# A change to a kernel

A Trainium2 kernel in raw Bass. Each change is traced through the code before it is run; then its result is given, and at the end why.

## The inputs

From the reference program:

~~~python
D_MODEL = 1024
BATCH = 1
SEQ = 512
DEPTH = 2
CHUNK = 64
N_MIXERS = 2
POOL_WINDOWS = (2, 4, 8, 16)
N_POOL_GROUPS = len(POOL_WINDOWS)
POOL_GROUP_DIM = D_MODEL // N_POOL_GROUPS
CONV_WIDTH = 3
D_FF = ((8 * D_MODEL // 3 + 255) // 256) * 256
N_SUB = 3
N_MOD = 3
RMS_EPS = 1e-6
N_POOL_LAYERS = (DEPTH + 1) // 2
N_CONV_LAYERS = DEPTH // 2
DEPTH_2 = 1
GRID_W = 64
CTX_LEN = 256
HEAD_DIM = 128
N_Q_HEADS = 8
N_KV_HEADS = 2
Q_PER_KV = N_Q_HEADS // N_KV_HEADS
Q_BLOCK = 128
ROPE_THETA = 10000.0
GLA_HEADS = 4
GLA_DK = D_MODEL // (2 * GLA_HEADS)
GLA_DV = D_MODEL // GLA_HEADS
GLA_GATE_RANK = 16
GLA_GATE_NORM = 16.0
GLA_CHUNK = 64
D_FF_2 = 4 * D_MODEL
EPS = 1e-6
IN_SIZES = (
    N_KV_HEADS * HEAD_DIM,
    N_KV_HEADS * HEAD_DIM,
    GLA_HEADS * GLA_DK,
    GLA_HEADS * GLA_DV,
    GLA_GATE_RANK,
    GLA_GATE_RANK,
    N_Q_HEADS * HEAD_DIM,
    GLA_HEADS * GLA_DK,
    GLA_HEADS * GLA_DV,
    D_MODEL,
    D_MODEL,
)
N_CTX_GROUPS = 6
def setup_inputs(seed=0):
    out = dict(first_inputs(seed))
    for name, value in second_inputs(seed + 1).items():
        if name != "x":
            out[name + "_2"] = value
    return out
def setup_inputs(seed=0):
    import zlib
    import numpy as np
    out = dict(_drawn_inputs(seed))
    spreads = {}
    factors = {'ctx_2': 3.956,
     'c_ctx_2': 3.236,
     'norm1_2': 8.0,
     'q_norm_2': 8.0,
     'k_norm_2': 8.0,
     'w_gk_fwd_2': 5.098,
     'b_gk_fwd_2': 22.434,
     'w_gk_bwd_2': 4.707,
     'b_gk_bwd_2': 21.472,
     'gla_norm_2': 23.188,
     'norm2_2': 16.267}
    for name, (base, spread) in spreads.items():
        noise = np.random.default_rng([zlib.crc32(name.encode()), seed]).standard_normal(out[name].shape)
        drawn = base * np.exp(spread * noise) if base else spread * noise
        out[name] = jnp.asarray(drawn.astype(out[name].dtype))
    for name, factor in factors.items():
        out[name] = (out[name] * factor).astype(out[name].dtype)
    return out
~~~

## The kernel

This version passes the check below. Parts that the changes do not touch are left out, as marked.

~~~python
from contextlib import ExitStack
import numpy as np
import concourse.bass as bass
from concourse import mybir
P = 128
D = 1024
KD = D // P
T = 512
TC = 256
TA = T + TC
F = 2816
FH = F // P // 2
# ... lines 13 to 15 left out
HD = 128
# ... lines 17 to 20 left out
DV = 256
RANK = 16
CH = 128
NC_ = T // CH
# ... lines 25 to 36 left out
VEC_ROWS = {}
# ... lines 38 to 47 left out
IN_UNITS = FH
OUT_UNITS = KD
FFN_UNITS = 2 * (IN_UNITS + OUT_UNITS)
U_FFN = [0, FFN_UNITS + 1, 2 * FFN_UNITS + 1, 3 * FFN_UNITS + 1 + 16]
U_POOL = FFN_UNITS
U_CONV = 3 * FFN_UNITS + 1
# ... lines 54 to 70 left out
def host_tables():
    ident = np.eye(P, dtype=np.float32)
    half = HD // 2
# ... lines 74 to 98 left out
class At:
    def __init__(self, base, i=None, stride=0):
        self.base, self.i, self.stride = base, i, stride
    def __add__(self, n):
        return At(self.base + n, self.i, self.stride)
    def __sub__(self, n):
        return At(self.base - n, self.i, self.stride)
    @property
    def v(self):
        return self.base if self.i is None else self.i * self.stride + self.base
    def times(self, n):
        return At(self.base * n, self.i, self.stride * n)
    def half(self):
        return At(self.base // 2, self.i, self.stride // 2)
    @property
    def slot(self):
        return self.base % 2
def wait(eng, sem, at):
    assert at.base > 0 or at.i is None
    if at.base > 0:
        eng.wait_ge(sem, at.v)
def at(n):
    return At(n)
# ... lines 122 to 127 left out
def each(eng, count, pre, post, step):
    for n, pairs in spans(count, pre, post):
        if pairs:
            with eng.Fori(0, pairs) as i:
                for s in range(2):
                    step(At(n + s, i, 2))
        else:
            step(At(n))
def build(nc, ins, out):
    ctx_ = ExitStack()
    with ctx_:
# ... lines 139 to 144 left out
        W_RAW = [sb(f"w_raw{s}", [P, FULL]) for s in range(2)]
        W_HI = [sb(f"w_hi{s}", [P, FULL], F32R) for s in range(2)]
        W_LO = [sb(f"w_lo{s}", [P, FULL], F32R) for s in range(2)]
        X = sb("x_res", [P, KD, T])
        H_HI = sb("h_hi", [P, KD, TA], F32R)
        H_LO = sb("h_lo", [P, KD, TA], F32R)
        IDENT = sb("ident", [P, P])
        ONES_D = sb("ones_d", [P, 2])
        ONES = sb("ones", [P, P])
        ONES_HD = sb("ones_hd", [P, 1])
        EPS_C = sb("eps_c", [P, 1])
        VECS = sb("vecs", [P, NVT * P])
        COND = sb("cond", [P, 24])
        MODS = sb("mods", [P, 8 * 24 + 16])
        GAIN = sb("gain", [P, 9 * KD])
        GATE = sb("gate", [P, 8 * KD])
        RSTD4 = sb("rstd4", [P, 8])
        DIAG = sb("diag", [P, 4, P])
# ... lines 163 to 170 left out
        ADA = [view(f"ada{h}", 44 + 6 * h, [P, 1536]) for h in range(2)]
        ACC = view("ada_acc", 56, [P, 3 * D])
        SA = [view(f"silu_a{s}", 68 + 2 * s, [P, T]) for s in range(2)]
        GT = [view(f"g_t{s}", 72 + 2 * s, [P, T]) for s in range(2)]
        ACC_C = view("ada_acc_ctx", 76, [P, 2 * D])
        X_ROWS = view("x_rows", 0, [P, 4, D])
        V_ROWS = view("vec_rows", 16, [P, NVT, P])
        PH = view("pool_h", 0, [P, KD, T])
        PS_A = view("pool_a", 16, [P, 2, T])
        PS_B = view("pool_b", 20, [P, 2, T])
# ... lines 181 to 232 left out
        BANK = [PS[:, b * T:(b + 1) * T] for b in range(8)]
# ... lines 234 to 238 left out
        evac_done = sem("evac_done")
# ... lines 240 to 242 left out
        ada_landed = [sem(f"ada_landed{h}") for h in range(2)]
        ada_used = [sem(f"ada_used{h}") for h in range(2)]
        acc_cleared = sem("acc_cleared")
        mod_summed = sem("mod_summed")
        mod_read = sem("mod_read")
        mod_done = sem("mod_done")
# ... lines 249 to 263 left out
        rb_made = sem("rb_made")
        rstd_made = sem("rstd_made")
        xr_made = sem("xr_made")
        h_made = sem("h_made")
        h_hi_made = sem("h_hi_made")
        h_ready = sem("h_ready")
# ... lines 270 to 285 left out
        (c_landed, c_turned, c_made, csq_made, csq_summed, cms_made, crt_made, crs_made, cdiag_made, crb_made, cxr_made, ch_made, tab2_landed, wgk_zero, wgk_landed, lr_made, z_made, z_out, z_min, z_exp, z_ln, g_made, b_made, kd_arg, kd_e, eb_made, kd_made, qb_made, kdt_t, kdt_made, sp_made, st_made, lv_d, lv_abs, lv_e, lv_q, lv_k, lv_mm, lv_cp, dg_mm, dg_made, o_mm, o_cp, o_sq, o_ms, o_rt, o_rs, o_diag, o_rb, o_xr, o_done, sg_made, tab3_landed, k_raw, k_sq, k_ms, k_rt, k_rs, k_diag, k_rb, k_x, k_rot, k_cos, k_sin, k_made, vs_made, q_sq, q_rot, q_rt, q_rs, q_sc, q_cos, q_sin, q_made, sc_made, mx_made, nb_made, p_exp, p_rr, p_norm, p_t, pt_made, pv_made, at_made, a_hi_made, a_ready, sig_made, y_a, y_g, y_hi_made, y_ready, relu_made, m_hi_made, m_ready, row_t) = (sem(n) for n in ("c_landed", "c_turned", "c_made", "csq_made", "csq_summed", "cms_made", "crt_made", "crs_made", "cdiag_made", "crb_made", "cxr_made", "ch_made", "tab2_landed", "wgk_zero", "wgk_landed", "lr_made", "z_made", "z_out", "z_min", "z_exp", "z_ln", "g_made", "b_made", "kd_arg", "kd_e", "eb_made", "kd_made", "qb_made", "kdt_t", "kdt_made", "sp_made", "st_made", "lv_d", "lv_abs", "lv_e", "lv_q", "lv_k", "lv_mm", "lv_cp", "dg_mm", "dg_made", "o_mm", "o_cp", "o_sq", "o_ms", "o_rt", "o_rs", "o_diag", "o_rb", "o_xr", "o_done", "sg_made", "tab3_landed", "k_raw", "k_sq", "k_ms", "k_rt", "k_rs", "k_diag", "k_rb", "k_x", "k_rot", "k_cos", "k_sin", "k_made", "vs_made", "q_sq", "q_rot", "q_rt", "q_rs", "q_sc", "q_cos", "q_sin", "q_made", "sc_made", "mx_made", "nb_made", "p_exp", "p_rr", "p_norm", "p_t", "pt_made", "pv_made", "at_made", "a_hi_made", "a_ready", "sig_made", "y_a", "y_g", "y_hi_made", "y_ready", "relu_made", "m_hi_made", "m_ready", "row_t"))
# ... lines 287 to 291 left out
            return VECS[:, VEC_ROWS[name][0] + a:VEC_ROWS[name][0] + b]
        def ada_view(g):
            w = ins["ada_w"][g // 3] if g < 6 else ins["w_ada_2"][0]
# ... lines 295 to 300 stand in the diff
        block = ctx_.enter_context(nc.Block())
        @block.sync
        def _(sp):
            sp.dma_start(X_ROWS[:], ins["x"][0].rearrange("(c p) d -> p c d", p=P)).then_inc(in_landed, 16)
            for name, (row, rows) in VEC_ROWS.items():
# ... lines 306 to 310 left out
                while done < rows:
                    r = row + done
                    n = min(rows - done, P - r % P)
                    sp.dma_start(V_ROWS[r % P:r % P + n, r // P, :], src[done:done + n, :]).then_inc(vec_landed, 16)
                    done += n
            sp.dma_start(IDENT[:], ins["t_ident"]).then_inc(tab_landed, 16)
            def unit(u, kt, width, *src):
                wait(sp, lo_done, u - 1)
                dst = W_RAW[u.slot][:, 0:kt * width * len(src)]
                if len(src) == 2:
                    dst = dst.rearrange("p (k g m) -> p k g m", k=kt, g=2)
                    for g in range(2):
                        sp.dma_start(dst[:, :, g, :], src[g]).then_inc(landed[u.slot], 16)
                else:
# ... lines 325 to 363 stand in the diff
            sp.wait_ge(evac_done, U_POOL)
            sp.dma_start(EDGE[:], ins["t_edge"]).then_inc(tab_landed, 16)
            ffn(1)
# ... lines 367 to 369 left out
            each(sp, 8, 0, 0, lambda j: unit(
                j + U_CONV, KD, P, w_cin[:, :, 1, bass.ds(j.times(P).v, P)], w_cin[:, :, 2, bass.ds(j.times(P).v, P)]))
            each(sp, 4, 0, 0, lambda j: unit(
# ... lines 373 to 378 left out
            sp.wait_ge(evac_done, U_LR)
            sp.dma_start(C_ROWS[:], ins["ctx_2"][0].rearrange("(c p) d -> p c d", p=P)).then_inc(c_landed, 16)
            sp.dma_start(MASKS[:], ins["t_masks"]).then_inc(tab2_landed, 16)
            sp.dma_start(KEEP[:], ins["t_keep"]).then_inc(tab2_landed, 16)
# ... lines 383 to 404 left out
            with sp.Fori(1, KD + 1) as i:
                col = lambda c0: bass.ds(At(c0 - P, i, P).v, P)
# ... lines 407 to 421 left out
            for c in range(4):
                sp.wait_ge(out_made, c + 1)
                sp.dma_start(out[c * P:(c + 1) * P, :], X_ROWS[:, c, :]).then_inc(out_sem, 16)
            sp.wait_ge(out_sem, 64)
        @block.gpsimd
        def _(pool):
            nc.gpsimd.memset(ONES[:], 1.0).then_inc(const_ready, 1)
            nc.gpsimd.memset(ONES_D[:, 0:1], 1.0 / D)
            nc.gpsimd.memset(ONES_D[:, 1:2], 1.0 / DV)
# ... lines 431 to 441 stand in the diff
        def _(act):
            def split_hi(u):
                act.wait_ge(landed[u.slot], (u.half().times(32) + 32).v)
# ... lines 445 to 473 stand in the diff
                act.wait_ge(x_turned, k + 1)
# ... lines 475 to 522 stand in the diff
            for k in range(KD):
                act.wait_ge(c_made, k + 1)
                wait(act, csq_summed, at(k - 1))
                nc.scalar.activation(SG[k % 2][:, 0:TC], C_X[:, k, :], ACT.Square).then_inc(csq_made, 1)
            act.wait_ge(cms_made, 1)
            nc.scalar.activation(STAT[:, 0:2], BANK[7][:, 0:2], ACT.Sqrt, bias=EPS_C[:]).then_inc(crt_made, 1)
            for k in range(KD):
                act.wait_ge(ch_made, k + 1)
                nc.scalar.copy(H_HI[:, k, T:TA], SG[k % 2][:, 0:TC]).then_inc(h_hi_made, 1)
# ... lines 532 to 540 left out
            with act.Fori(0, GH_ // 2) as i:
                for s in range(2):
# ... lines 543 to 545 left out
                    for d in range(2):
                        zd = hd.times(2) + (d + 1)
                        bias = VECS[:, bass.ds((hd + VEC_ROWS[("b_gk_fwd_2", "b_gk_bwd_2")[d]][0]).v, 1)]
# ... lines 549 to 616 left out
            with act.Fori(0, KD) as i:
                u = At(U_D, i, 2)
                split_hi(u + 1)
# ... lines 620 to 623 left out
                split_hi(u + 2)
            act.wait_ge(evac_done, U_WO)
            for k in range(KD):
                nc.scalar.copy(H_HI[:, k, 0:T], Y[:, k, :]).then_inc(y_hi_made, 1)
# ... lines 628 to 634 stand in the diff
                    split_hi(u + 1)
                    act.wait_ge(pe_done, (u + 1).v)
                    act.wait_ge(evac_done, u.v)
                    for m in range(2):
                        nc.scalar.activation(SA[m][:], BANK[2 * u.slot + m][:], ACT.Relu).then_inc(relu_made, 1)
                for j in range(4):
                    if not (last and j == 3):
                        split_hi(q.times(8) + (U_MLP + 5 + j))
            with act.Fori(0, 3) as i:
# ... lines 644 to 649 left out
        def _(dve):
            def split_lo(u):
                dve.wait_ge(hi_done, (u + 1).v)
                n = unit_size(u.base)
                nc.vector.tensor_tensor(W_LO[u.slot][:, 0:n], W_RAW[u.slot][:, 0:n],
                                        W_HI[u.slot][:, 0:n].bitcast(F32), ALU.subtract).then_inc(lo_done, 1)
            def ada(g, k):
                for h in range(2):
                    dve.wait_ge(ada_landed[h], ((k + (8 * g + 1)).times(16)).v)
                    if h == 0 and k.base == 0:
                        dve.wait_ge(acc_cleared, g + 1 + (g >= 6))
                    wait(dve, ada_used[h], k + 8 * g)
                    acc = ACC[:, 1536 * h:1536 * (h + 1)]
                    cond = 0 if g < 6 else 8
                    if g == 6:
                        n = 1536 if h == 0 else 512
                        acc_c = ACC_C[:, 1536 * h:1536 * h + n]
                        nc.vector.scalar_tensor_tensor(acc_c, ADA[h][:, 0:n], COND[:, bass.ds((k + 16).v, 1)],
                                                       acc_c, ALU.mult, ALU.add)
                    nc.vector.scalar_tensor_tensor(acc, ADA[h][:], COND[:, bass.ds((k + cond).v, 1)],
                                                   acc, ALU.mult, ALU.add).then_inc(ada_used[h], 1)
            def modulation(g):
                bias = vecs("ada_b", 24 * g, 24 * g + 24) if g < 6 else vecs("b_ada_2", 24 * (g - 6), 24 * (g - 6) + 24)
                gain = vecs("norm_g", 8 * g, 8 * g + 8) if g < 6 else vecs(("norm1_2", "norm2_2")[g - 6], 0, 8)
                dve.wait_ge(mod_summed, g + 1)
                m = MODS[:, 24 * g:24 * g + 24]
                nc.vector.tensor_tensor(m, BANK[7][:, 0:24], bias, ALU.add).then_inc(mod_read, 1)
                if g == 6:
                    nc.vector.tensor_tensor(MODS[:, 192:208], BANK[7][:, 24:40], bias[:, 0:16], ALU.add).then_inc(mod_read, 1)
                dve.wait_ge(mod_read, MOD_READ[g])
                nc.vector.scalar_tensor_tensor(GAIN[:, 8 * g:8 * g + 8], m[:, 8:16], 1.0, gain, ALU.add, ALU.mult).then_inc(mod_done, 1)
                gate = GATE[:, 8 * g:8 * g + 8]
                if g in FFN_NORM:
                    nc.vector.tensor_scalar(gate, m[:, 16:24], 0.5, None, ALU.mult).then_inc(mod_done, 1)
                elif g == 1:
                    nc.vector.tensor_tensor(gate, m[:, 16:24], vecs("pool_scale", 0, 8), ALU.mult).then_inc(mod_done, 1)
                else:
# ... lines 687 to 695 stand in the diff
                    else:
                        dve.wait_ge(sq_summed, KD * r + k)
                        nc.vector.tensor_tensor(SSQ[:], SSQ[:], sq[k % 2][:], ALU.add).then_inc(sq_summed, 1)
            def rstd_diag(r):
                dve.wait_ge(rt_made, r + 1)
                nc.vector.reciprocal(RSTD4[:, 0:4], RSTD4[:, 4:8]).then_inc(rs_made, 1)
# ... lines 702 to 726 stand in the diff
            def add_branch(m, bank, gate):
                mm = bass.ds(m.v, 1)
                x = X[:, mm, :].rearrange("p a t -> p (a t)")
                return nc.vector.scalar_tensor_tensor(x, bank[:], GATE[:, bass.ds((m + 8 * gate).v, 1)], x, ALU.mult, ALU.add)
            def ffn(f):
                for half in range(2):
                    g = FFN_GROUPS[f][half]
                    base = U_FFN[f] + half * (IN_UNITS + OUT_UNITS)
# ... lines 735 to 741 stand in the diff
                        tile = lambda b: b[:, bass.ds(j.v, 1), :].rearrange("p a t -> p (a t)")
# ... lines 743 to 791 stand in the diff
                h = PH[:, 2 * gi:2 * gi + 2, :]
                dve.wait_ge(h_made, KD + 2 * gi + 2)
                src, dst, s = h, PS_A, 1
                while s < w:
                    nc.vector.tensor_tensor(dst[:, :, s:T], src[:, :, s:T], src[:, :, 0:T - s], ALU.add)
                    nc.vector.tensor_copy(dst[:, :, 0:s], src[:, :, 0:s]).then_inc(pool_step, 1)
                    steps += 1
                    dve.wait_ge(pool_step, steps)
                    src, dst = dst, (PS_B if dst is PS_A else PS_A)
# ... lines 801 to 805 left out
                for a in range(2):
                    nc.vector.scalar_tensor_tensor(PH[:, 2 * gi + a, :], src[:, a, :], 1.0 / w, PH[:, 2 * gi + a, :],
                                                   ALU.mult, ALU.subtract).then_inc(pool_mixed, 1)
                for k in (2 * gi, 2 * gi + 1):
# ... lines 810 to 816 stand in the diff
                else:
                    dve.wait_ge(pe_done, U_POOL + 1)
# ... lines 819 to 835 stand in the diff
                dve.wait_ge(evac_done, (u + 1).v)
                cv = CV[:, bass.ds(j.v, 1), :].rearrange("p a t -> p (a t)")
                tap = lambda n: VECS[:, bass.ds((j + (VEC_ROWS["conv_w"][0] + 8 * n)).v, 1)]
                nc.vector.tensor_scalar(cv, uu[:, 0:T], tap(0), None, ALU.mult).then_inc(cv_1, 1)
                dve.wait_ge(cv_1, (j + 1).v)
# ... lines 841 to 847 stand in the diff
                split_lo(u + 1)
                dve.wait_ge(pe_done, (u + 1).v)
                for a in range(2):
                    m = j.times(2) + a
                    tile = lambda b: b[:, bass.ds(m.v, 1), :].rearrange("p a t -> p (a t)")
                    mul = nc.vector.tensor_tensor(GT[a][:], BANK[2 * u.slot + a][:], tile(CV), ALU.mult)
                    mul.then_inc(cz_made, 1)
                    dve.wait_ge(cz_made, (m + 1).v)
                    if a == 1:
                        nc.vector.tensor_copy(tile(Z_HI), GT[a][:]).then_inc(evac_done, 1)
                        dve.wait_ge(evac_done, (u + 1).v)
                    else:
                        nc.vector.tensor_copy(tile(Z_HI), GT[a][:]).then_inc(z_hi_made, 1)
                        dve.wait_ge(z_hi_made, (j + 1).v)
                    nc.vector.tensor_tensor(tile(Z_LO), GT[a][:], tile(Z_HI).bitcast(F32), ALU.subtract).then_inc(z_ready, 1)
            each(dve, 4, 0, 0, b_unit)
# ... lines 864 to 877 stand in the diff
            norm_split(7, 6)
            for k in range(KD):
                dve.wait_ge(csq_made, k + 1)
                if k == 0:
                    nc.vector.tensor_copy(SSQ[:, 0:TC], SG[0][:, 0:TC]).then_inc(csq_summed, 1)
                else:
                    dve.wait_ge(csq_summed, k)
                    nc.vector.tensor_tensor(SSQ[:, 0:TC], SSQ[:, 0:TC], SG[k % 2][:, 0:TC], ALU.add).then_inc(csq_summed, 1)
# ... lines 886 to 888 left out
            for c in range(2):
                nc.vector.tensor_scalar(DIAG[:, c, :], IDENT[:], STAT[:, 2 + c:3 + c], None, ALU.mult).then_inc(cdiag_made, 1)
            dve.wait_ge(crb_made, 1)
            def ctx_lo(k):
                dve.wait_ge(h_hi_made, H_BASE[7] + KD + k + 1)
                nc.vector.tensor_tensor(H_LO[:, k, T:TA], SG[k % 2][:, 0:TC], H_HI[:, k, T:TA].bitcast(F32),
                                        ALU.subtract).then_inc(h_ready, 1)
            for k in range(KD):
                nc.vector.tensor_tensor(GT[k % 2][:, 0:TC], C_X[:, k, :], BANK[6][:, 0:TC], ALU.mult).then_inc(cxr_made, 1)
                dve.wait_ge(cxr_made, k + 1)
                nc.vector.tensor_scalar(SG[k % 2][:, 0:TC], GT[k % 2][:, 0:TC], GAIN[:, 64 + k:65 + k],
                                        MODS[:, 192 + k:193 + k], ALU.mult, ALU.add).then_inc(ch_made, 1)
# ... lines 901 to 911 left out
            def gla_dir(hd, d, pb):
# ... lines 913 to 953 left out
                for n, c in enumerate(order):
                    if n == 0:
                        nc.vector.tensor_copy(ST[d][:, c, :], PS[:, pb * T + 3 * DV:pb * T + 4 * DV]).then_inc(st_made, 1)
                    else:
                        dve.wait_ge(st_made, (s0 + n).v)
                        before = order[n - 1]
                        col = before * CH + (CH - 1 if d == 0 else 0)
# ... lines 961 to 1050 left out
            with dve.Fori(0, NKV) as kv:
                for ui in range(2):
# ... lines 1053 to 1072 left out
                    for m in range(2):
                        a = At(2 * ui + m, kv, 4)
                        def bias(c):
# ... lines 1076 to 1095 left out
            for k in range(KD):
                dve.wait_ge(a_hi_made, k + 1)
                nc.vector.tensor_tensor(A_LO[:, k, :], AT_T[:, k, :], A_HI[:, k, :].bitcast(F32), ALU.subtract).then_inc(a_ready, 1)
            dve.wait_ge(a_ready, KD)
            for k in range(KD):
                dve.wait_ge(a_hi_made, KD + k + 1)
                nc.vector.tensor_tensor(L_LO[:, k, :], O_T[:, k, :], L_HI[:, k, :].bitcast(F32), ALU.subtract).then_inc(a_ready, 1)
            with dve.Fori(0, KD) as i:
# ... lines 1104 to 1113 left out
                nc.vector.tensor_tensor(y, y, SGB[1][:], ALU.add).then_inc(evac_done, 1)
            for k in range(KD):
                dve.wait_ge(y_hi_made, k + 1)
                nc.vector.tensor_tensor(H_LO[:, k, 0:T], Y[:, k, :], H_HI[:, k, 0:T].bitcast(F32), ALU.subtract).then_inc(y_ready, 1)
# ... lines 1118 to 1129 stand in the diff
                    split_lo(u + 1)
                    for m in range(2):
                        t = 2 * j + m
                        n = q.times(8) + (t + 1)
                        dve.wait_ge(relu_made, n.v)
                        mul = nc.vector.tensor_tensor(GT[m][:], SA[m][:], BANK[2 * u.slot + m], ALU.mult)
# ... lines 1136 to 1141 left out
                        nc.vector.tensor_copy(G_HI[:, t, :], GT[m][:]).then_inc(m_hi_made, 1)
                        dve.wait_ge(m_hi_made, n.v)
                        nc.vector.tensor_tensor(G_LO[:, t, :], GT[m][:], G_HI[:, t, :].bitcast(F32), ALU.subtract).then_inc(m_ready, 1)
# ... lines 1145 to 1156 left out
        def _(pe):
            def products(u, kt, tiles, rhs_hi, rhs_lo, ready=None, banks=None, cols=T, bank_cols=0, first=True):
# ... lines 1159 to 1164 left out
                lo = W_LO[u.slot][:, 0:n].rearrange("p (k m) -> p k m", k=kt)
                for k in range(kt):
                    if ready:
                        ready(k)
                    for m in range(tiles):
                        dst = banks[m][:, bank_cols:bank_cols + cols]
# ... lines 1171 to 1177 left out
            def mod_sums(g):
                for h in range(2):
                    pe.wait_ge(ada_used[h], 8 * g + 8)
                wait(pe, mod_read, at(MOD_READ.get(g - 1, 0)))
                for t in range(24):
                    last = pe.matmul(BANK[7][:, t:t + 1], ACC[:, t * P:(t + 1) * P], ONES[:, 0:1], start=True, stop=True)
                if g == 6:
                    for t in range(16):
                        last = pe.matmul(BANK[7][:, 24 + t:25 + t], ACC_C[:, t * P:(t + 1) * P], ONES[:, 0:1], start=True, stop=True)
                last.then_inc(mod_summed, 1)
            def norm(r):
                pe.wait_ge(sq_summed, KD * (r + 1))
                for c in range(4):
# ... lines 1191 to 1199 stand in the diff
                    base = U_FFN[f] + half * (IN_UNITS + OUT_UNITS)
                    q0 = (2 * f + half) * FH
                    pe.wait_ge(lo_done, base + 1)
                    if half == 0:
                        pe.wait_ge(h_ready, H_BASE[FFN_NORM[f]] + 1)
                    def in_unit(j):
                        ready = None
# ... lines 1207 to 1217 stand in the diff
            pe.wait_ge(vec_landed, 16 * N_VEC_DMAS)
            for t in range(NVT):
                n = min(P, NVEC - t * P)
                last = pe.transpose(BANK[6][:, t * P:t * P + n], V_ROWS[0:n, t, :], IDENT[0:n, 0:n])
            last.then_inc(vec_turned, 1)
            pe.wait_ge(in_landed, 16)
            for k in range(KD):
                wait(pe, x_made, at(k - 3))
                for c in range(4):
                    last = pe.transpose(BANK[k % 4][:, c * P:(c + 1) * P], X_ROWS[:, c, k * P:(k + 1) * P], IDENT[:])
# ... lines 1228 to 1235 stand in the diff
            hi = W_HI[U_POOL % 2][:].rearrange("p (g k m) -> p g k m", g=4, k=2)
            lo = W_LO[U_POOL % 2][:].rearrange("p (g k m) -> p g k m", g=4, k=2)
            for gi in range(4):
# ... lines 1239 to 1241 left out
                for m in range(2):
                    dst = BANK[2 * (gi % 2) + m][:]
                    for k in range(2):
                        kk, cc = 2 * gi + k, slice(m * P, (m + 1) * P)
                        pe.matmul(dst, hi[:, gi, k, cc], H_HI[:, kk, 0:T], start=(k == 0), stop=False)
                        pe.matmul(dst, hi[:, gi, k, cc], H_LO[:, kk, 0:T], start=False, stop=False)
                        last = pe.matmul(dst, lo[:, gi, k, cc], H_HI[:, kk, 0:T], start=False, stop=(k == 1))
# ... lines 1249 to 1251 left out
            norm(3)
            ffn(2)
            norm(4)
# ... lines 1255 to 1261 stand in the diff
                products(j + (U_CONV + 12), KD, 2, h_part(Z_HI), h_part(Z_LO), ready).then_inc(pe_done, 1)
            each(pe, 4, 0, 2, out_pair)
            norm(5)
# ... lines 1265 to 1280 left out
            pe.wait_ge(h_ready, H_BASE[7] + 2 * KD)
# ... lines 1282 to 1285 left out
            def ctx_products(u, cols, width, dst):
                hi = W_HI[u.slot][:, 0:KD * width].rearrange("p (k m) -> p k m", k=KD)
                lo = W_LO[u.slot][:, 0:KD * width].rearrange("p (k m) -> p k m", k=KD)
# ... lines 1289 to 1291 left out
            def token_products(u, banks):
# ... lines 1293 to 1295 left out
                lo = W_LO[u.slot][:].rearrange("p (k m) -> p k m", k=KD)
                for t in range(TA // P):
                    dst = banks[t // 2][:, DV * (t % 2):DV * (t % 2 + 1)]
# ... lines 1299 to 1306 left out
            lo = W_LO[u.slot][:, 0:KD * 2 * RANK].rearrange("p (k m) -> p k m", k=KD)
# ... lines 1308 to 1311 left out
            with pe.Fori(0, GH_ // 2) as i:
                for s in range(2):
# ... lines 1314 to 1357 left out
                    products(u + 2, KD, 2, h_part(H_HI), h_part(H_LO)).then_inc(pe_done, 1)
# ... lines 1359 to 1365 left out
                    for e in range(2):
                        ee = slice(e * P, (e + 1) * P)
                        for c in range(NC_):
                            cc = slice(c * CH, (c + 1) * CH)
                            dst = BANK[pb + e][:, cc]
                            pe.matmul(dst, V[:, c, ee], AM[:, cc], start=True, stop=False)
                            pe.matmul(dst, ST[0][:, c, ee], QB[0][:, cc], start=False, stop=False)
                            last = pe.matmul(dst, ST[1][:, c, ee], QB[1][:, cc], start=False, stop=True)
                    last.then_inc(o_mm, 1)
                    pe.wait_ge(o_sq, (hd.times(2) + 2).v)
                    for c in range(NC_):
                        for e in range(2):
# ... lines 1378 to 1386 stand in the diff
                last = ctx_products(u, slice(h * P, (h + 1) * P), 2 * P, BANK[4][:, TC * h:TC * (h + 1)])
            last.then_inc(pe_done, 1)
            token_products(at(U_V), [BANK[2], BANK[3], BANK[5]]).then_inc(pe_done, 1)
# ... lines 1390 to 1396 left out
            for h in range(NKV):
                for t in range(6):
                    dst = BANK[6 + h][:, t * P:(t + 1) * P] if t < 4 else BANK[0][:, TC * h + (t - 4) * P:TC * h + (t - 3) * P]
# ... lines 1400 to 1455 left out
            with pe.Fori(0, KD) as i:
# ... lines 1457 to 1462 left out
                lo = W_LO[u.slot][:].rearrange("p (k m) -> p k m", k=KD)
# ... lines 1464 to 1469 left out
            def out_pair(j):
                ready = (lambda k: pe.wait_ge(y_ready, k + 1)) if j.base == 0 else None
# ... lines 1472 to 1474 left out
            def quarter(q):
                for j in range(4):
                    ready = (lambda k: pe.wait_ge(h_ready, H_BASE[8] + k + 1)) if j == 0 else None
                    products(q.times(8) + (U_MLP + j), KD, 2, h_part(H_HI), h_part(H_LO), ready).then_inc(pe_done, 1)
                for j in range(4):
                    ready = (lambda k: pe.wait_ge(m_ready, (q.times(8) + (k + 1)).v)) if j == 0 else None
# ... lines 1481 to 1508 left out
~~~

## The check

Each version is built for the chip and then run in the instruction-level simulator with its race detector on. The run must end, and the outputs must be finite and agree with the reference within bounds. A version can fail by a data race, a semaphore race, a deadlock, NaN or inf, wrong values, a read of memory that it has not written, or a refusal by the build. The simulator fills memory that was never written with NaN and refuses most reads of bytes that still belong to an earlier tile.

## Change 1, to the kernel above

~~~diff
--- before.py
+++ after.py
@@ -295,6 +295,8 @@
             return w.rearrange("(k p) m -> p k m", p=P), 3 * D * (g % 3)
         FFN_GROUPS = [(1, 2), (3, 4), (5, 6), (7, None)]
         FFN_NORM = [0, 2, 3, 5]
+        FFN_NEXT = [1, 3, 4, 6]
+        EARLY = {OUT_UNITS - 2: range(5), OUT_UNITS - 1: (5, 6)}
         H_BASE = {0: 0, 2: 8, 3: 16, 4: 24, 5: 32, 7: 40, 8: 56}
         MOD_READ = {g: g + 1 for g in range(6)} | {6: 8, 7: 9}
         MOD_DONE = {g: 2 * g + 2 for g in range(6)} | {6: 15, 7: 17}
@@ -325,39 +327,23 @@
                     dst = dst.rearrange("p (k m) -> p k m", k=kt)
                     for rows in (slice(0, kt // 2), slice(kt // 2, kt)):
                         sp.dma_start(dst[:, rows, :], src[0][:, rows, :]).then_inc(landed[u.slot], 16)
-            def ada(g, k):
-                w, col = ada_view(g)
-                for h in range(2):
-                    wait(sp, ada_used[h], k + 8 * g)
-                    sp.dma_start(ADA[h][:], w[:, bass.ds(k.v, 1), col + 1536 * h:col + 1536 * (h + 1)]
-                                 .rearrange("p a m -> p (a m)")).then_inc(ada_landed[h], 16)
             def ffn(f):
                 layer, s = f // 2, f % 2
                 w_in = ins["ffn_w_in"][layer, s].rearrange("(k p) (g m) -> p k g m", p=P, g=2)
                 w_out = ins["ffn_w_out"][layer, s].rearrange("(k p) m -> p k m", p=P)
                 for half in range(2):
-                    g = FFN_GROUPS[f][half]
                     base = U_FFN[f] + half * (IN_UNITS + OUT_UNITS)
                     def in_unit(j):
                         if j.base >= 2 or base > 0:
                             c = (j + half * FH).times(P).v
                             unit(j + base, KD, P, w_in[:, :, 0, bass.ds(c, P)], w_in[:, :, 1, bass.ds(c, P)])
-                        if g is not None and (j.base % 2 == 1):
-                            ada(g, (j - 1).half())
-                        if g is not None and j.base == IN_UNITS - 1:
-                            ada(g, at(5))
-                    each(sp, IN_UNITS, 0 if base else 2, 1, in_unit)
+                    each(sp, IN_UNITS, 2, 1, in_unit)
                     def out_unit(m):
                         unit(m + (base + IN_UNITS), FH, P,
                              w_out[:, half * FH:(half + 1) * FH, bass.ds(m.times(P).v, P)])
-                        if g is not None and m.i is None and m.base < 2:
-                            ada(g, at(6 + m.base))
                     each(sp, OUT_UNITS, 2, 2, out_unit)
             w_in0 = ins["ffn_w_in"][0, 0].rearrange("(k p) (g m) -> p k g m", p=P, g=2)
             unit(at(0), KD, P, w_in0[:, :, 0, 0:P], w_in0[:, :, 1, 0:P])
-            ada(0, at(0))
-            with sp.Fori(0, 7) as i:
-                ada(0, At(1, i, 1))
             unit(at(1), KD, P, w_in0[:, :, 0, P:2 * P], w_in0[:, :, 1, P:2 * P])
             ffn(0)
             unit(at(U_POOL), KD, 2 * P, ins["pool_w"][0].rearrange("g (k p) m -> p (g k) m", p=P))
@@ -431,11 +417,21 @@
             nc.gpsimd.memset(ONES_HD[:], 1.0 / HD).then_inc(const_ready, 1)
             nc.gpsimd.memset(EPS_C[:], EPS).then_inc(const_ready, 1)
             nc.gpsimd.memset(ACC[:], 0.0).then_inc(acc_cleared, 1)
-            for g in range(1, 8):
-                pool.wait_ge(mod_summed, g)
-                if g == 6:
-                    nc.gpsimd.memset(ACC_C[:], 0.0).then_inc(acc_cleared, 1)
-                nc.gpsimd.memset(ACC[:], 0.0).then_inc(acc_cleared, 1)
+            def ada(g, k):
+                w, col = ada_view(g)
+                for h in range(2):
+                    wait(pool, ada_used[h], k + 8 * g)
+                    pool.dma_start(ADA[h][:], w[:, bass.ds(k.v, 1), col + 1536 * h:col + 1536 * (h + 1)]
+                                   .rearrange("p a m -> p (a m)")).then_inc(ada_landed[h], 16)
+            for g in range(8):
+                if g > 0:
+                    pool.wait_ge(mod_summed, g)
+                    if g == 6:
+                        nc.gpsimd.memset(ACC_C[:], 0.0).then_inc(acc_cleared, 1)
+                    nc.gpsimd.memset(ACC[:], 0.0).then_inc(acc_cleared, 1)
+                ada(g, at(0))
+                with pool.Fori(0, 7) as i:
+                    ada(g, At(1, i, 1))
             pool.wait_ge(evac_done, U_LR)
             nc.gpsimd.memset(W_GK[0:2 * RANK], 0.0).then_inc(wgk_zero, 1)
         @block.scalar
@@ -445,29 +441,42 @@
                 wait(act, pe_done, u - 1)
                 n = unit_size(u.base)
                 nc.scalar.copy(W_HI[u.slot][:, 0:n], W_RAW[u.slot][:, 0:n]).then_inc(hi_done, 1)
-            def squares(r, ready):
-                for k in range(KD):
+            def squares(r, ready, tiles=range(KD)):
+                for k in tiles:
                     ready(k)
                     wait(act, sq_summed, at(KD * r + k - 1))
                     nc.scalar.activation((SA if r == 7 else GT)[k % 2][:], X[:, k, :], ACT.Square).then_inc(sq_made, 1)
             def root(r):
                 act.wait_ge(ms_made, r + 1)
                 nc.scalar.activation(RSTD4[:, 4:8], BANK[6][:, 0:4], ACT.Sqrt, bias=EPS_C[:]).then_inc(rt_made, 1)
-            def h_hi(r):
+            def h_hi(r, g):
                 for k in range(KD):
-                    act.wait_ge(h_made, KD * r + k + 1)
+                    act.wait_ge(xr_made, KD * r + k + 1)
+                    if k >= 2:
+                        act.wait_ge(h_ready, H_BASE[r] + k - 1)
+                    nc.scalar.activation(SA[k % 2][:], GT[k % 2][:], ACT.Identity,
+                                         bias=MODS[:, 24 * g + k:24 * g + k + 1]).then_inc(h_made, 1)
+                    act.wait_ge(h_made, KD * (r - (r > 6)) + k + 1)
                     nc.scalar.copy(H_HI[:, k, 0:T], SA[k % 2][:]).then_inc(h_hi_made, 1)
+            def after_ffn(f):
+                return lambda k: act.wait_ge(evac_done, U_FFN[f] + FFN_UNITS - OUT_UNITS + k + 1)
             def ffn(f):
                 for half in range(2):
                     base = U_FFN[f] + half * (IN_UNITS + OUT_UNITS)
                     def in_unit(j):
                         u = j + base
-                        split_hi(u + 1)
+                        if half or j.i is not None or j.base:
+                            split_hi(u + 1)
                         act.wait_ge(pe_done, (u + 1).v)
                         wait(act, evac_done, u - 1)
                         nc.scalar.activation(SA[u.slot][:], BANK[2 * u.slot][:], ACT.Silu).then_inc(silu_made, 1)
-                    each(act, IN_UNITS, 0 if base else 2, 1, in_unit)
-                    each(act, OUT_UNITS, 2, 2, lambda m: split_hi(m + (base + IN_UNITS + 1)))
+                    def out_unit(m):
+                        split_hi(m + (base + IN_UNITS + 1))
+                        if half and m.i is None and m.base >= OUT_UNITS - 2:
+                            squares(FFN_NEXT[f], after_ffn(f), EARLY[m.base])
+                    each(act, IN_UNITS, 2, 1, in_unit)
+                    each(act, OUT_UNITS, 2, 2, out_unit)
+                squares(FFN_NEXT[f], after_ffn(f), (KD - 1,))
             act.wait_ge(vec_ready, 1)
             nc.scalar.activation(COND[:], VECS[:, 0:24], ACT.Silu).then_inc(cond_ready, 1)
             for k in range(KD):
@@ -475,48 +484,48 @@
                 nc.scalar.copy(X[:, k, :], BANK[k % 4][:]).then_inc(x_made, 1)
             act.wait_ge(const_ready, 3)
             squares(0, lambda k: act.wait_ge(x_made, k + 1))
+            split_hi(at(0))
+            split_hi(at(1))
             root(0)
-            split_hi(at(0))
-            h_hi(0)
-            def after_ffn(f):
-                return lambda k: act.wait_ge(evac_done, U_FFN[f] + FFN_UNITS - OUT_UNITS + k + 1)
+            h_hi(0, 0)
             ffn(0)
-            squares(1, after_ffn(0))
+            split_hi(at(U_POOL + 1))
             root(1)
             for k in range(KD):
                 act.wait_ge(pool_mixed, k + 1)
                 nc.scalar.copy(H_HI[:, k, 0:T], PH[:, k, :]).then_inc(p_hi_made, 1)
-            split_hi(at(U_POOL + 1))
             squares(2, lambda k: act.wait_ge(pool_added, k // 2 + 1) if k < 6 else
                     act.wait_ge(evac_done, U_POOL + 1))
+            split_hi(at(U_FFN[1] + 1))
             root(2)
-            h_hi(2)
+            h_hi(2, 2)
             ffn(1)
-            squares(3, after_ffn(1))
+            split_hi(at(U_FFN[2] + 1))
             root(3)
-            h_hi(3)
+            h_hi(3, 3)
             ffn(2)
-            squares(4, after_ffn(2))
+            split_hi(at(U_CONV + 1))
             root(4)
-            h_hi(4)
+            h_hi(4, 4)
             def cv_unit(j):
                 u = j + U_CONV
-                split_hi(u + 1)
+                if j.i is not None or j.base:
+                    split_hi(u + 1)
                 act.wait_ge(pe_done, (u + 1).v)
                 wait(act, evac_done, u - 1)
                 nc.scalar.copy(C_T[u.slot][:], BANK[2 * u.slot][:]).then_inc(cv_c, 1)
-            each(act, 8, 0, 0, cv_unit)
+            each(act, 8, 2, 0, cv_unit)
             each(act, 4, 0, 0, lambda j: split_hi(j + (U_CONV + 9)))
             each(act, 4, 0, 2, lambda j: split_hi(j + (U_CONV + 13)))
             squares(5, lambda k: act.wait_ge(evac_done, U_CONV + 12 + k // 2 + 1))
+            split_hi(at(U_FFN[3] + 1))
             root(5)
-            h_hi(5)
+            h_hi(5, 5)
             ffn(3)
-            squares(6, after_ffn(3))
             root(6)
-            squares(7, lambda k: act.wait_ge(h_made, KD * 6 + k + 1))
+            squares(7, lambda k: act.wait_ge(xr_made, KD * 6 + k + 1))
             root(7)
-            h_hi(7)
+            h_hi(7, 6)
             for k in range(KD):
                 act.wait_ge(c_turned, 2 * (k // 2) + 2)
                 nc.scalar.copy(C_X[:, k, :], BANK[k // 2][:, TC * (k % 2):TC * (k % 2 + 1)]).then_inc(c_made, 1)
@@ -628,7 +637,7 @@
             each(act, 4, 0, 2, lambda j: split_hi(j + (U_WO + 1)))
             squares(8, lambda k: act.wait_ge(evac_done, U_WO + k // 2 + 1))
             root(8)
-            h_hi(8)
+            h_hi(8, 7)
             def quarter(q, last=False):
                 for j in range(4):
                     u = q.times(8) + (U_MLP + j)
@@ -687,9 +696,9 @@
                     nc.vector.tensor_copy(gate, m[:, 16:24]).then_inc(mod_done, 1)
                 if g == 6:
                     nc.vector.scalar_tensor_tensor(GAIN[:, 64:72], MODS[:, 200:208], 1.0, gain, ALU.add, ALU.mult).then_inc(mod_done, 1)
-            def square_sums(r):
+            def square_sums(r, tiles=range(KD)):
                 sq = SA if r == 7 else GT
-                for k in range(KD):
+                for k in tiles:
                     dve.wait_ge(sq_made, KD * r + k + 1)
                     if k == 0:
                         nc.vector.tensor_copy(SSQ[:], sq[0][:]).then_inc(sq_summed, 1)
@@ -702,25 +711,22 @@
                 dve.wait_ge(rs_made, r + 1)
                 for c in range(4):
                     nc.vector.tensor_scalar(DIAG[:, c, :], IDENT[:], RSTD4[:, c:c + 1], None, ALU.mult).then_inc(diag_made, 1)
-            def normed(r, k, dst, gain, shift=None):
+            def normed(r, k, dst, gain):
                 if k == 0:
                     dve.wait_ge(rb_made, r + 1)
-                nc.vector.tensor_tensor(GT[k % 2][:], X[:, k, :], BANK[5][:], ALU.mult).then_inc(xr_made, 1)
-                dve.wait_ge(xr_made, KD * r + k + 1)
-                if shift is None:
-                    nc.vector.tensor_scalar(dst, GT[k % 2][:], gain, None, ALU.mult).then_inc(h_made, 1)
-                else:
-                    nc.vector.tensor_scalar(dst, GT[k % 2][:], gain, shift, ALU.mult, ALU.add).then_inc(h_made, 1)
-            def norm_split(r, g):
+                nc.vector.scalar_tensor_tensor(dst, X[:, k, :], gain, BANK[5][:], ALU.mult, ALU.mult).then_inc(xr_made, 1)
+            def norm_split(r, g, ahead=None, tiles=range(KD)):
                 def lo(k):
                     dve.wait_ge(h_hi_made, H_BASE[r] + k + 1)
                     nc.vector.tensor_tensor(H_LO[:, k, 0:T], SA[k % 2][:], H_HI[:, k, 0:T].bitcast(F32),
                                             ALU.subtract).then_inc(h_ready, 1)
-                square_sums(r)
+                square_sums(r, tiles)
+                if ahead is not None:
+                    split_lo(at(ahead))
                 rstd_diag(r)
                 dve.wait_ge(mod_done, MOD_DONE[g])
                 for k in range(KD):
-                    normed(r, k, SA[k % 2][:], GAIN[:, 8 * g + k:8 * g + k + 1], MODS[:, 24 * g + k:24 * g + k + 1])
+                    normed(r, k, GT[k % 2][:], GAIN[:, 8 * g + k:8 * g + k + 1])
                     if k >= 1:
                         lo(k - 1)
                 lo(KD - 1)
@@ -735,7 +741,10 @@
                     q0 = (2 * f + half) * FH
                     def in_unit(j):
                         u, q = j + base, j + q0
-                        split_lo(u + 1)
+                        if half or j.i is not None or j.base:
+                            split_lo(u + 1)
+                        if g is not None and j.i is not None:
+                            ada(g, j - 2)
                         dve.wait_ge(silu_made, (q + 1).v)
                         nc.vector.tensor_tensor(GT[u.slot][:], SA[u.slot][:], BANK[2 * u.slot + 1][:], ALU.mult).then_inc(evac_done, 1)
                         dve.wait_ge(evac_done, (u + 1).v)
@@ -743,49 +752,37 @@
                         nc.vector.tensor_copy(tile(G_HI), GT[u.slot][:]).then_inc(g_hi_made, 1)
                         dve.wait_ge(g_hi_made, (q + 1).v)
                         nc.vector.tensor_tensor(tile(G_LO), GT[u.slot][:], tile(G_HI).bitcast(F32), ALU.subtract).then_inc(g_ready, 1)
-                        if g is not None and (j.base % 2 == 1):
-                            ada(g, (j - 1).half())
-                        if g is not None and j.base == IN_UNITS - 1:
-                            ada(g, at(5))
-                    each(dve, IN_UNITS, 0 if base else 2, 1, in_unit)
+                    each(dve, IN_UNITS, 2, 1, in_unit)
                     def out_unit(m):
                         u = m + (base + IN_UNITS)
                         split_lo(u + 1)
+                        if half and m.i is None and m.base >= OUT_UNITS - 2:
+                            square_sums(FFN_NEXT[f], EARLY[m.base])
                         dve.wait_ge(pe_done, (u + 1).v)
                         add_branch(m, BANK[2 * u.slot], FFN_NORM[f]).then_inc(evac_done, 1)
-                        if g is not None and m.i is None and m.base < 2:
-                            ada(g, at(6 + m.base))
-                        if g is not None and m.i is None and m.base == 6:
+                        if g is not None and m.i is None and m.base == 1:
                             modulation(g)
                     each(dve, OUT_UNITS, 2, 2, out_unit)
             dve.wait_ge(vec_turned, 1)
             nc.vector.tensor_copy(VECS[:, 0:NVEC], BANK[6][:, 0:NVEC]).then_inc(vec_ready, 1)
             square_sums(0)
-            rstd_diag(0)
             split_lo(at(0))
+            split_lo(at(1))
             dve.wait_ge(cond_ready, 1)
             ada(0, at(0))
             with dve.Fori(0, 7) as i:
                 ada(0, At(1, i, 1))
             modulation(0)
-            def h_first():
-                def lo(k):
-                    dve.wait_ge(h_hi_made, k + 1)
-                    nc.vector.tensor_tensor(H_LO[:, k, 0:T], SA[k % 2][:], H_HI[:, k, 0:T].bitcast(F32),
-                                            ALU.subtract).then_inc(h_ready, 1)
-                dve.wait_ge(mod_done, MOD_DONE[0])
-                for k in range(KD):
-                    normed(0, k, SA[k % 2][:], GAIN[:, k:k + 1], MODS[:, k:k + 1])
-                    if k >= 1:
-                        lo(k - 1)
-                lo(KD - 1)
-            h_first()
+            norm_split(0, 0, None, ())
             ffn(0)
-            square_sums(1)
+            square_sums(1, (KD - 1,))
+            split_lo(at(U_POOL + 1))
             rstd_diag(1)
             dve.wait_ge(mod_done, MOD_DONE[1])
             for k in range(KD):
-                normed(1, k, PH[:, k, :], GAIN[:, 8 + k:9 + k], MODS[:, 24 + k:25 + k])
+                normed(1, k, PH[:, k, :], GAIN[:, 8 + k:9 + k])
+                dve.wait_ge(xr_made, KD + k + 1)
+                nc.vector.tensor_scalar(PH[:, k, :], PH[:, k, :], MODS[:, 24 + k:25 + k], None, ALU.add).then_inc(h_made, 1)
             dve.wait_ge(tab_landed, 32)
             steps = 0
             for gi, w in enumerate(POOL_WINDOWS):
@@ -810,7 +807,6 @@
                     dve.wait_ge(p_hi_made, k + 1)
                     nc.vector.tensor_tensor(H_LO[:, k, 0:T], PH[:, k, :], H_HI[:, k, 0:T].bitcast(F32),
                                             ALU.subtract).then_inc(p_ready, 1)
-            split_lo(at(U_POOL + 1))
             for gi in range(4):
                 if gi < 3:
                     dve.wait_ge(pool_mm, gi + 1)
@@ -819,17 +815,18 @@
                 for a in range(2):
                     last = add_branch(at(2 * gi + a), BANK[2 * (gi % 2) + a], 1)
                 last.then_inc(pool_added if gi < 3 else evac_done, 1)
-            norm_split(2, 2)
+            norm_split(2, 2, U_FFN[1] + 1)
             ffn(1)
-            norm_split(3, 3)
+            norm_split(3, 3, U_FFN[2] + 1, (KD - 1,))
             ffn(2)
-            norm_split(4, 4)
+            norm_split(4, 4, U_CONV + 1, (KD - 1,))
             for s in range(2):
                 nc.vector.memset(U_T[s][:, 0:2], 0.0).then_inc(cv_zero, 1)
             def cv_unit(j):
                 u = j + U_CONV
                 uu = U_T[u.slot]
-                split_lo(u + 1)
+                if j.i is not None or j.base:
+                    split_lo(u + 1)
                 dve.wait_ge(cv_c, (j + 1).v)
                 dve.wait_ge(cv_zero, 2)
                 nc.vector.tensor_tensor(uu[:, 2:T + 2], C_T[u.slot][:], BANK[2 * u.slot + 1][:], ALU.mult).then_inc(evac_done, 1)
@@ -841,7 +838,7 @@
                 nc.vector.scalar_tensor_tensor(cv, uu[:, 1:T + 1], tap(1), cv, ALU.mult, ALU.add).then_inc(cv_2, 1)
                 dve.wait_ge(cv_2, (j + 1).v)
                 nc.vector.scalar_tensor_tensor(cv, uu[:, 2:T + 2], tap(2), cv, ALU.mult, ALU.add).then_inc(cv_3, 1)
-            each(dve, 8, 0, 0, cv_unit)
+            each(dve, 8, 2, 0, cv_unit)
             dve.wait_ge(cv_3, 8)
             def b_unit(j):
                 u = j + (U_CONV + 8)
@@ -864,14 +861,16 @@
             def out_pair(j):
                 u = j + (U_CONV + 12)
                 split_lo(u + 1)
+                if j.i is None and j.base == 3:
+                    square_sums(5, range(6))
                 dve.wait_ge(pe_done, (u + 1).v)
                 for a in range(2):
                     last = add_branch(j.times(2) + a, BANK[2 * u.slot + a], 4)
                 last.then_inc(evac_done, 1)
             each(dve, 4, 0, 2, out_pair)
-            norm_split(5, 5)
+            norm_split(5, 5, U_FFN[3] + 1, (6, 7))
             ffn(3)
-            square_sums(6)
+            square_sums(6, (KD - 1,))
             rstd_diag(6)
             for k in range(KD):
                 normed(6, k, X[:, k, :], vec("final_g", k))
@@ -1118,12 +1117,14 @@
             def out_pair(j):
                 u = j + U_WO
                 split_lo(u + 1)
+                if j.i is None and j.base == 3:
+                    square_sums(8, range(6))
                 dve.wait_ge(pe_done, (u + 1).v)
                 for a in range(2):
                     last = add_branch(j.times(2) + a, BANK[2 * u.slot + a], 6)
                 last.then_inc(evac_done, 1)
             each(dve, 4, 0, 2, out_pair)
-            norm_split(8, 7)
+            norm_split(8, 7, None, (6, 7))
             def quarter(q, last_one=False):
                 for j in range(4):
                     u = q.times(8) + (U_MLP + j)
@@ -1191,9 +1192,7 @@
                     last = pe.matmul(BANK[6][:, c:c + 1], SSQ[:, c * P:(c + 1) * P], ONES_D[:, 0:1], start=True, stop=True)
                 last.then_inc(ms_made, 1)
                 pe.wait_ge(diag_made, 4 * (r + 1))
-                for c in range(4):
-                    last = pe.matmul(BANK[5][:, c * P:(c + 1) * P], ONES[:], DIAG[:, c, :], start=True, stop=True)
-                last.then_inc(rb_made, 1)
+                pe.matmul(BANK[5][:], ONES[:], DIAG[:].rearrange("p c t -> p (c t)"), start=True, stop=True).then_inc(rb_made, 1)
             def ffn(f):
                 for half in range(2):
                     g = FFN_GROUPS[f][half]
@@ -1207,11 +1206,11 @@
                         if half == 0 and j.base == 0 :
                             ready = lambda k: pe.wait_ge(h_ready, H_BASE[FFN_NORM[f]] + k + 1)
                         products(j + base, KD, 2, h_part(H_HI), h_part(H_LO), ready).then_inc(pe_done, 1)
-                    each(pe, IN_UNITS, 0 if base else 2, 1, in_unit)
+                    each(pe, IN_UNITS, 2, 1, in_unit)
                     def out_unit(m):
                         ready = (lambda k: pe.wait_ge(g_ready, q0 + k + 1)) if m.base == 0 else None
                         products(m + (base + IN_UNITS), FH, 1, h_part(G_HI), h_part(G_LO), ready).then_inc(pe_done, 1)
-                        if g is not None and m.i is None and m.base == 6:
+                        if g is not None and m.i is None and m.base == 1:
                             mod_sums(g)
                     each(pe, OUT_UNITS, 2, 2, out_unit)
             pe.wait_ge(tab_landed, 16)
@@ -1228,8 +1227,8 @@
                 last.then_inc(x_turned, 1)
             pe.wait_ge(const_ready, 3)
             pe.wait_ge(vec_ready, 1)
+            mod_sums(0)
             norm(0)
-            mod_sums(0)
             ffn(0)
             norm(1)
             pe.wait_ge(lo_done, U_POOL + 1)
@@ -1255,7 +1254,7 @@
             def cv_unit(j):
                 ready = (lambda k: pe.wait_ge(h_ready, H_BASE[4] + k + 1)) if j.base == 0 else None
                 products(j + U_CONV, KD, 2, h_part(H_HI), h_part(H_LO), ready).then_inc(pe_done, 1)
-            each(pe, 8, 0, 0, cv_unit)
+            each(pe, 8, 2, 0, cv_unit)
             each(pe, 4, 0, 0, lambda j: products(j + (U_CONV + 8), KD, 2, h_part(H_HI), h_part(H_LO)).then_inc(pe_done, 1))
             def out_pair(j):
                 ready = (lambda k: pe.wait_ge(z_ready, k + 1)) if j.base == 0 else None
@@ -1378,9 +1377,7 @@
                             last = pe.matmul(BANK[6][:, c:c + 1], QL[e][:, c * CH:(c + 1) * CH], ONES_D[:, 1:2], start=(e == 0), stop=(e == 1))
                     last.then_inc(o_ms, 1)
                     pe.wait_ge(o_diag, (hd + 1).v)
-                    for c in range(NC_):
-                        last = pe.matmul(BANK[7][:, c * P:(c + 1) * P], ONES[:], DIAG[:, c, :], start=True, stop=True)
-                    last.then_inc(o_rb, 1)
+                    pe.matmul(BANK[7], ONES[:], DIAG[:].rearrange("p c t -> p (c t)"), start=True, stop=True).then_inc(o_rb, 1)
             u = at(U_K)
             products(u, KD, 2, h_part(H_HI), h_part(H_LO))
             for h in range(NKV):
~~~

### Trace

1. The hunks in order.
- Tables: `FFN_NEXT` and `EARLY` are new.
- sync: all `ada` DMAs leave, and in-unit loops always peel 2.
- gpsimd: for each g it clears ACC (ACC_C too at g=6), then issues the `ADA` DMAs.
- scalar: `squares` takes tiles, `h_hi` now adds the shift (GT to SA, `h_made`), squares run early in `ffn`, and some units are split ahead.
- vector: `normed` is one instruction counting `xr_made`. `norm_split` gains `ahead` and `tiles`, `ada` moves into the looped in-units, `modulation` moves to m=1, and `square_sums` is split.
- tensor: one 512-column broadcast into BANK[5] or BANK[7], and `mod_sums` moves to m=1 and before `norm(0)`.

2. Do the peeled loops give eight ada steps? IN_UNITS is 11: units 0 and 1, four pairs for 2..9, then 10. `ada(g, j - 2)` runs only with `j.i`, so k = 2i+s = 0..7. In group 1, k=0 waits `ada_landed` 144 and `ada_used` 8; k=7 waits 256 and 15. `acc_cleared` is waited at `k.base == 0`. The gpsimd side issues k=0, then `At(1,i,1)` = 1..7. Each reload of `ADA[h]` waits for the preceding `ada_used[h]`, so one DMA per semaphore is in flight. The counts agree.

3. Can `mod_sums` at m=1 hang? PE needs `ada_used` 8g+8, which DVE reaches by in-unit 9. DVE's m=1 waits `pe_done`, adds, then waits `mod_summed`; PE issues product m=1 first and `mod_sums` next. BANK[7] is apart from banks 0 and 2. At the start, DVE does `square_sums(0)`, both splits and ada before `modulation(0)`, and none of them needs `norm(0)`. No cycle.

4. GT and SA in the new norm. DVE writes GT[0] at k=0, ACT waits `xr_made` 8r+1, writes SA[0], then H_HI. `normed(1)` uses GT[1]. `lo(0)` waits `h_hi_made` before `normed(2)` rewrites GT[0], so ACT's read of it is over. ACT's k=2 waits `h_ready` H_BASE+1, meaning `lo(0)` has read SA[0]. k=7 waits H_BASE+6, meaning `lo(5)` has read SA[1]. MODS is ready because DVE waited `mod_done` before the first `xr_made`.

5. Is `h_made` counted right once r=6 gives none? Rounds 0..5 give 48 (r=1 from the pool's shift add). r=7 waits 48+k+1, which is `KD * (r - (r > 6))`, and r=8 waits 56+k+1. `squares(7)` now waits `xr_made` 48+k+1, and `normed(6)` writes X with that increment. The pool wait `KD + 2 * gi + 2` still matches.

6. Early squares. With half 1 and m=6, ACT splits the next unit, then squares tiles 0..4, waiting evac of outs 0..4. DVE at m=6 has already evacuated outs 0..5 and sums those tiles. At m=7 tiles 5 and 6 need outs 5 and 6, both done. Tile 7 follows the loop on both engines. For r=5 and r=8, tiles 0..5 need pairs 0..2, and DVE sums them before pair 3. GT is free: its last FFN reader precedes the DVE evacuations that ACT awaits. Deadlock is ruled out there.

7. Split-ahead. `split_hi(at(U_POOL + 1))` needs `pe_done` U_POOL, reached when ffn(0) ends. Its landing needs sync past `evac_done` U_POOL, also reached. ACT does square 7, split, root; DVE does sum 7, split_lo, diag. U_FFN[1]+1 needs `pe_done` U_POOL+1, which `squares(2)` has awaited through evac. U_FFN[2]+1, U_CONV+1 and U_FFN[3]+1 follow the same counts. Each first in-unit skips its split, so none is done twice. Unit 1 at the start uses untouched slot 1 and waits `landed[1]` 32.

8. Operand rules. `scalar_tensor_tensor(dst, X, gain, BANK[5])` has one PSUM tensor, which the Trainium skill's PSUM page allows. The broadcast moves 512 fp32 columns, one bank, within that page's limit. The SWDGE loads do not cast.

9. When is `ADA` now written? It is `view(f"ada{h}", 44 + 6 * h, [P, 1536])`, 6 KiB each, so bytes 44..56 KiB of the shared region. Formerly sync issued group 7 inside ffn(3), after unit waits past the conv. Now `pool.wait_ge(mod_summed, g)` with g=7 passes during ffn(2), half 1, out-unit 1, since group 6 is summed there. `ada(7, at(0))` then waits only `ada_used` 56, already met. Both ADA halves are filled before the conv and stay live until ffn(3) in-unit 2. k=1 waits `ada_used` 57, so it stays back. Group 3 likewise sits in ADA through the pool stage, but PH, PS_A and PS_B end at 24 KiB.

10. What does the conv stage hold? CV, Z_HI and Z_LO are each eight T-wide fp32 tiles, 16 KiB, 48 KiB in all, plus C_T and U_T of about 4 KiB each. Their placements are in left-out lines. Can three 16 KiB blocks avoid 44..56? GT at 72..76 is in use and ACC at 56..68 has been cleared for group 7, so only 0..44 and the part above 76 remain. 0..44 takes two blocks. A third above 76 would end at 92.

11. Does 92 fit? Outside the region, W takes 6 × 8 = 48 KiB, X 16, and H_HI and H_LO 48, making 112. VECS, DIAG, SSQ, IDENT, ONES, MODS and the small ones add roughly 8 or 9. The SBUF page gives about 208 usable, leaving near 87. A third block above 76 thus appears not to fit, and 32..48 is the natural place, crossing ADA[0] at 44..48. The escape is a Z tile sharing CV's bytes, which the `cz_made` wait would permit; the printed lines do not show it.

12. If they cross, what orders them? The group 7 DMA waits on `mod_summed` and `ada_used`, neither tied to conv reads or writes. DVE conv writes do not wait `ada_landed` for group 7. DVE's next such wait is in ffn(3). So DMA bytes and conv tiles would be unordered, and conv would also overwrite row block k=0 of group 7.

13. Weighing. Counts, splits, banks and norm buffers all close. The remaining danger is the early group 7 load into 44..56 KiB during the conv, where size arithmetic points to an overlap with no ordering wait. The forecast is a data race, held moderately because the view offsets are left out.

Verdict before the run: it fails with a data race (chance of passing: 44 in 100).

### Result

The version passed the check.

## Why change 1 passed

A near version deadlocked:

~~~text
DeadlockException: Deadlock detected!
simulate(): machine quiescent with 36 timeline(s) still parked — deadlock:
  core 0 I-12239: parked on SemWait { wait: SyncWait { sync_type: semaphore, id: 158, ant_name: Some("csq_summed"), wait_mode: sem_ge_imm, wait_value: Some(8), wait_reg: None }, receive_overhead_ns: 29 }
  core 0 I-15256: parked on SemWait { wait: SyncWait { sync_type: semaphore, id: 96, ant_name: Some("barrier_Pool_Activation_PE_DVE_SP_gather"), wait_mode: sem_ge_imm, wait_value: Some(4), wait_reg: None }, receive_overhead_ns: 8 }
[cut]
~~~

From that version to this one:

~~~diff
--- before.py
+++ after.py
@@ -457,5 +457,5 @@
                     nc.scalar.activation(SA[k % 2][:], GT[k % 2][:], ACT.Identity,
                                          bias=MODS[:, 24 * g + k:24 * g + k + 1]).then_inc(h_made, 1)
-                    act.wait_ge(h_made, KD * r + k + 1)
+                    act.wait_ge(h_made, KD * (r - (r > 6)) + k + 1)
                     nc.scalar.copy(H_HI[:, k, 0:T], SA[k % 2][:]).then_inc(h_hi_made, 1)
             def after_ffn(f):
~~~

The place that could most easily break is the count of `h_made` once `h_hi` produces the increments itself. Rounds 0 to 5 add 8 each, round 1 through the shift add into `PH`, so 48 stand. Round 6 now adds none: `normed(6, ...)` counts only `xr_made`. In round 7, k=0, ACT's own `activation(...).then_inc(h_made, 1)` brings 49, and `act.wait_ge(h_made, KD * (r - (r > 6)) + k + 1)` asks for 49. Round 8 ends at 64 likewise.

The near version asked for `KD * r + k + 1`, which is 57. The only increments that could follow lie behind that wait on ACT, so it can never be met. ACT then never reaches the context squares with `csq_made`, DVE cannot add to `csq_summed`, and the message shows an instruction parked on `csq_summed` at 8: downstream of the cause. The `h_made` wait itself is not in the visible part of the message, so that link rests on the code and on the diff: the wait's constant is the only line that differs, and with it mended the run ends. The old kernel could use `KD * r` in this wait because `normed` raised `h_made` in round 6 too.

The deciding rule comes from the code: a wait may ask only for what the increments before it can supply.

The data transfers of group 7 do start earlier, and the run reported no race. The conv views' offsets are not printed.

On a chip. No chip run of this version is shown, and a pass in the simulator leaves that open.

The trace in hindsight. Steps 10 and 11 went wrong. Step 9 rightly found that `pool.wait_ge(mod_summed, g)` with g=7 passes in ffn(2), so both `ADA` halves are written before the conv. Step 10 then took CV, Z_HI and Z_LO as three separate blocks. Step 11 sized W from `FULL`, whose value is not printed, and called 32..48 KiB "the natural place". It named a possible sharing of bytes and still leaned on the overlap, and step 13 ranked that guess above every closed count. The printed code gives only ADA at 44 to 56 KiB and no conv offset, so a race had no printed pair of accesses. The passing version does not show that fault; which placement avoids it is not printed.

Step 5 was right and met the real trap: 48 after round 5, `KD * (r - (r > 6))` for 7 and 8. It did not remark that ACT waits there on its own increments, so any larger constant stops ACT for good.

To carry over. When a round of a repeated stage stops raising a shared semaphore, recount every later wait on it, above all where the waiting engine is itself the producer. An overlap inferred from offsets that are not printed is no evidence for a race.
